# A change to a kernel

A Trainium2 kernel in Tile for eight cores. Each change is traced through the code before it is run; then its result is given, and at the end why.

## The inputs

From the reference program:

~~~python
D_MODEL = 1024
BATCH = 1
SEQ = 512
DEPTH = 2
GRID_W = 64
CTX_LEN = 256
EPS = 1e-6
N_REC = (DEPTH + 1) // 2
N_ATT = DEPTH // 2
A_HEADS = 4
A_KEY = 128
A_VAL = D_MODEL // (2 * A_HEADS)
A_QK = A_HEADS * A_KEY
A_V = A_HEADS * A_VAL
B_HEADS = 4
B_VAL = D_MODEL // (2 * B_HEADS)
B_KEY = B_VAL // 2
B_QK = B_HEADS * B_KEY
B_V = B_HEADS * B_VAL
B_GATE_RANK = 16
GLA_GATE_NORM = 16.0
LA_CHUNK = 32
REC_WIDTHS = (A_QK, A_QK, A_QK, A_V, A_V, B_QK, B_QK, B_V, B_GATE_RANK, B_GATE_RANK, B_V)
REC_IN = sum(REC_WIDTHS)
REC_OUT = A_V + B_V
C_HEAD_DIM = 64
C_HEADS = D_MODEL // C_HEAD_DIM
C_KV_HEADS = 4
C_Q = C_HEADS * C_HEAD_DIM
C_KV = C_KV_HEADS * C_HEAD_DIM
WINDOW = 128
ATT_BLOCK = 128
ROPE_BASE = 10000.0
FFN_HIDDEN = -(-(8 * D_MODEL) // (3 * 256)) * 256
kernel_name = 'hybrid_hgrn2_gla_swa_dit_block'
_drawn_inputs = setup_float32
def setup_float32(seed: int = 0) -> dict:
    key = jax.random.key(0)
    ks = jax.random.split(key, 19)
    def nrm(k, shape, fan_in, gain=1.0):
        return jax.random.normal(k, shape, jnp.float32) * (gain * fan_in ** -0.5)
    return {
        'x': jax.random.normal(ks[0], (BATCH, SEQ, D_MODEL), jnp.float32),
        'c': jax.random.normal(ks[1], (BATCH, D_MODEL), jnp.float32),
        'ctx': jax.random.normal(ks[2], (BATCH, CTX_LEN, D_MODEL), jnp.float32),
        'c_ctx': jax.random.normal(ks[3], (D_MODEL,), jnp.float32),
        'ada_w': nrm(ks[4], (DEPTH, D_MODEL, 6 * D_MODEL), D_MODEL, 0.5),
        'ada_b': 0.02 * jax.random.normal(ks[5], (DEPTH, 6 * D_MODEL), jnp.float32),
        'norm_g': 1.0 + 0.05 * jax.random.normal(ks[6], (DEPTH, 4, D_MODEL), jnp.float32),
        'rec_w_in': nrm(ks[7], (N_REC, D_MODEL, REC_IN), D_MODEL),
        'rec_w_out': nrm(ks[8], (N_REC, REC_OUT, D_MODEL), REC_OUT),
        'rec_lb_logits': 0.5 * jax.random.normal(ks[9], (N_REC + 1, 2, A_QK), jnp.float32),
        'rec_w_g2': nrm(ks[10], (N_REC, 2, B_GATE_RANK, B_QK), B_GATE_RANK),
        'rec_b_g2': 0.1 * jax.random.normal(ks[11], (N_REC, 2, B_QK), jnp.float32),
        'rec_gn_a': 1.0 + 0.05 * jax.random.normal(ks[12], (N_REC, A_VAL), jnp.float32),
        'rec_gn_b': 1.0 + 0.05 * jax.random.normal(ks[13], (N_REC, B_VAL), jnp.float32),
        'att_w_qkv': nrm(ks[14], (N_ATT, D_MODEL, C_Q + 2 * C_KV), D_MODEL),
        'att_w_o': nrm(ks[15], (N_ATT, C_Q, D_MODEL), C_Q),
        'att_sink': 0.5 * jax.random.normal(ks[16], (N_ATT, C_HEADS), jnp.float32),
        'ffn_w_in': nrm(ks[17], (DEPTH, D_MODEL, 2 * FFN_HIDDEN), D_MODEL),
        'ffn_w_out': nrm(ks[18], (DEPTH, FFN_HIDDEN, D_MODEL), FFN_HIDDEN),
    }
def setup_float32(seed=0):
    import zlib
    import numpy as np
    out = dict(_drawn_inputs(seed))
    spreads = {}
    factors = {'rec_lb_logits': 6.447,
     'rec_b_g2': 5.602,
     'rec_gn_a': 5.418,
     'rec_gn_b': 5.057,
     'att_sink': 8.0}
    for name, (base, spread) in spreads.items():
        noise = np.random.default_rng([zlib.crc32(name.encode()), seed]).standard_normal(out[name].shape)
        drawn = base * np.exp(spread * noise) if base else spread * noise
        out[name] = __import__('jax').numpy.asarray(drawn.astype(out[name].dtype))
    for name, factor in factors.items():
        out[name] = (out[name] * factor).astype(out[name].dtype)
    return out
def setup_inputs():
    return {k: jnp.asarray(v).astype(jnp.bfloat16) for k, v in setup_float32(0).items()}
~~~

## The kernel

This version passes the check below. Parts that the changes do not touch are left out, as marked.

~~~python
import numpy as np
import ml_dtypes
import concourse.bass as bass
from concourse import mybir
BF = mybir.dt.bfloat16
F32 = mybir.dt.float32
U16 = mybir.dt.uint16
A = mybir.AluOpType
AF = mybir.ActivationFunctionType
AX = mybir.AxisListType
G8 = [list(range(8))]
DBG = None
EPS = 1e-6
ALL = ("core_a", "core_b", "hbm")
PAIR = ("core_a", "core_b")
def input_shard_spec():
    return {
        "rec_lb_logits": (None, "hbm", PAIR),
        "rec_w_g2": (None, "hbm", None, PAIR),
        "rec_b_g2": (None, "hbm", PAIR),
        "ffn_w_out": (None, ALL, None),
    }
def bf(a):
    return np.ascontiguousarray(a).astype(ml_dtypes.bfloat16)
def make_consts():
    c = {}
    eye = np.eye(128, dtype=np.float32)
    c["perm"] = bf(np.stack([eye, eye[:, ::-1]]))
    sel = np.zeros((128, 64), np.float32)
    sel[64:, :] = np.eye(64)
    rot = np.zeros((128, 128), np.float32)
    for i in range(64):
        rot[2 * i + 1, 2 * i] = -1.0
        rot[2 * i, 2 * i + 1] = 1.0
    c["cst"] = bf(np.concatenate([eye, sel, rot], axis=1))
    j = np.arange(128)[:, None]
    i = np.arange(128)[None, :]
    m = ((j // 64 == i // 64) & (j <= i)).astype(np.uint16)
    c["cmask"] = np.ascontiguousarray(np.tile(m, (1, 6)))
    rst = np.ones((128, 768), np.float32)
    rst[:, ::64] = 0.0
    c["rst"] = bf(rst)
    t = np.arange(512)
    half = 32
    inv = 10000.0 ** (-np.arange(0, half, 2, dtype=np.float32) / half)
    row = (t // 64).astype(np.float32)
    col = (t % 64).astype(np.float32)
    ang = np.concatenate([row[:, None] * inv, col[:, None] * inv], axis=-1)
    f = (np.arange(128) % 64) // 2
    angT = ang.T[f]
# ... lines 51 to 76 left out
def kernel(tc, ins, outs):
    nc = tc.nc
    out = outs[0]
    pid = nc.partition_id()
    hh = pid >> 1
    d = pid & 1
    cst = {k: nc.inline_tensor(v, name="cst_" + k) for k, v in make_consts().items()}
    ds = bass.ds
    def dbg(name, ap, dt=F32):
        if DBG is None or not isinstance(DBG, dict):
            return
        t = nc.dram_tensor("dbg_" + name, list(ap.shape), dt)
        nc.gpsimd.dma_start(out=t[:], in_=ap)
        DBG[name] = "dbg_" + name
    with tc.sbuf_pool(name="w", bufs=1) as wp, \
            tc.psum_pool(name="p2", bufs=3) as p2, tc.psum_pool(name="p1", bufs=2) as pp1:
        order = tc.manual_schedule(engines={mybir.EngineType.Activation})
        order.__enter__()
        mix = tc.sbuf_pool(name="mix", bufs=1)
        mp = mix.__enter__()
        sp = mp
        def lnexp():
            nc.scalar.preload_act_table_set("natural_log_exp_and_others")
        def b2():
            return p2.tile([128, 2, 512], F32, name="b2")
        def b1():
            return pp1.tile([128, 512], F32, name="b1")
        def keep(rhs, n):
            ps = b1()
            for _ in range(n):
                nc.tensor.matmul(ps[:, 0:rhs.shape[-1]], lhsT=ident, rhs=rhs, start=True, stop=True)
        def hold(dst, src):
            nc.gpsimd.tensor_copy(dst, src)
        def nodep(i, group):
            tc.declare_no_dep(i.ins, group=group, reason="the slots written are distinct")
        def b2h():
            return p2.tile([128, 2, 1024], BF, name="b2h", tag="b2")
        def b1h():
            return pp1.tile([128, 1024], BF, name="b1h", tag="b1")
        ld = nc.sync.dma_start
        lnexp()
        cs = wp.tile([128, 320], BF, name="cs")
        ld(out=cs[:], in_=cst["cst"][:, :])
        smc = sp.tile([16, 128], BF, name="smc")
        ld(out=smc[0:8, :], in_=ins["c"][0, :].rearrange("(a b) -> a b", a=8))
        ld(out=smc[8:16, :], in_=ins["c_ctx"][:].rearrange("(a b) -> a b", a=8))
        sm = sp.tile([64, 128], BF, name="sm")
        ld(out=sm[:], in_=ins["norm_g"].rearrange("l n (a b) -> (l n a) b", b=128))
        ident = cs[:, 0:128]
        sel = cs[:, 128:192]
        rot = cs[:, 192:320]
        gld = nc.gpsimd.dma_start
        ald = nc.scalar.dma_start
        W = ins["rec_w_in"]
        ada = ins["ada_w"]
        adab = ins["ada_b"]
        aw0 = mp.tile([128, 8, 256], BF, name="aw0", tag="aw")
        ald(out=aw0[:], in_=ada[0, :, ds(pid * 256, 256)].rearrange("(k p) c -> p k c", p=128))
        ab0 = sp.tile([1, 256], BF, name="ab0")
        smb = sp.tile([32, 128], BF, name="smb", tag="kTB")
        nc.gpsimd.memset(smb[:], 0.0)
        wg2 = mp.tile([16, 128], BF, name="wg2")
        gld(out=wg2[:, 0:64], in_=ins["rec_w_g2"][0, 0, :, :])
        gld(out=wg2[:, 64:128], in_=ins["rec_w_g2"][0, 0, :, :])
        ald(out=ab0[:], in_=adab[0:1, ds(pid * 256, 256)])
        wlr = mp.tile([128, 8, 16], BF, name="wlr")
        ld(out=wlr[:], in_=W[0, :, ds(d * 16 + 3584, 16)].rearrange("(k p) c -> p k c", p=128))
        xu = wp.tile([128, 2, 6144], BF, name="xu", tag="wqkv")
# ... lines 145 to 148 left out
        perm = mp.tile([128, 128], BF, name="perm")
# ... lines 150 to 153 left out
        pb = wp.tile([128, 4], F32, name="pb")
# ... lines 155 to 161 left out
        def wcol(name, off, n):
            t = mp.tile([128, 8, n], BF, name=name)
            ld(out=t[:], in_=W[0, :, ds(off, n)].rearrange("(k p) c -> p k c", p=128))
            return t
        def wsl(off, n):
            return W[0, :, ds(off, n)].rearrange("(k p) c -> p k c", p=128)
        wz = wcol("wz", d * 512 + hh * 128 + 512, 128)
        wqk = mp.tile([128, 8, 128], BF, name="wqk")
        ld(out=wqk[:, :, 0:64], in_=wsl(hh * 64 + 2560, 64))
        ld(out=wqk[:, :, 64:128], in_=wsl(hh * 64 + 2816, 64))
        wq = wcol("wq", hh * 128, 128)
        xo = sp.tile([96, 1024], BF, name="xo")
        ld(out=xo[0:64, :], in_=ins["x"][0, ds(pid * 64, 64), :])
        ld(out=xo[64:96, :], in_=ins["ctx"][0, ds(pid * 32, 32), :])
        wv = mp.tile([128, 8, 256], BF, name="wv")
        ld(out=wv[:, :, 0:128], in_=wsl(hh * 128 + 1536, 128))
        ld(out=wv[:, :, 128:256], in_=wsl(hh * 128 + 3072, 128))
        cmask = mp.tile([128, 768], U16, name="cmask")
        ld(out=cmask[:], in_=cst["cmask"][:, :])
        rst = mp.tile([128, 768], BF, name="rst")
        ld(out=rst[:], in_=cst["rst"][:, :])
        ab1 = sp.tile([1, 512], BF, name="ab1")
        ld(out=ab1[:], in_=adab[0:1, ds(pid * 512 + 2048, 512)])
        ab2 = wp.tile([1, 768], BF, name="ab2")
        ld(out=ab2[:], in_=adab[1:2, ds(pid * 768, 768)])
        aw1 = mp.tile([128, 8, 512], BF, name="aw1", tag="aw")
        ld(out=aw1[:], in_=ada[0, :, ds(pid * 512 + 2048, 512)].rearrange("(k p) c -> p k c", p=128))
        wg = wp.tile([128, 8, 1024], BF, name="wg", tag="wg")
        ld(out=wg[:, :, 0:512], in_=W[0, :, 2048:2560].rearrange("(k p) c -> p k c", p=128))
        ld(out=wg[:, :, 512:1024], in_=W[0, :, 3616:4128].rearrange("(k p) c -> p k c", p=128))
        rope = wp.tile([128, 2, 64], F32, name="rope")
        ld(out=rope[:], in_=cst["rope"][ds(pid, 1), :, :, :].rearrange("a p c t -> (a p) c t"))
        amask = wp.tile([128, 642], BF, name="amask")
        ld(out=amask[:], in_=cst["amask"][ds(pid, 1), :, :].rearrange("a p c -> (a p) c"))
        snk = wp.tile([128, 8], BF, name="snk")
        sk = ins["att_sink"][0, :].rearrange("(r e) -> e r", e=2)
        for e in range(2):
            ld(out=snk[e * 64:(e + 1) * 64, :], in_=sk[e:e + 1, :].to_broadcast([64, 8]))
        wout = wp.tile([128, 8, 1024], BF, name="wout", tag="wout")
        ld(out=wout[:], in_=ins["rec_w_out"][0].rearrange("(k p) c -> p k c", p=128))
        def ffn_load(l, mark=None):
            wi = wp.tile([128, 8, 704], BF, name="wi%d" % l, tag="wi")
            if mark is not None:
                hold(wi[:, 0, 0:704:352], mark.to_broadcast([128, 2]))
            fi = ins["ffn_w_in"]
            ld(out=wi[:, :, 0:352], in_=fi[l, :, ds(pid * 352, 352)].rearrange("(k p) c -> p k c", p=128))
            ld(out=wi[:, :, 352:704], in_=fi[l, :, ds(pid * 352 + 2816, 352)].rearrange("(k p) c -> p k c", p=128))
            return wi
        def ffn_load_out(l, mark=None):
            wo = wp.tile([128, 3, 1024], BF, name="wo%d" % l, tag="wo")
            if mark is not None:
                hold(wo[:, 0:3:2, 0:1], mark.unsqueeze(1).to_broadcast([128, 2, 1]))
            ld(out=wo[:, 0:2, :], in_=ins["ffn_w_out"][l, 0:256, :].rearrange("(k p) c -> p k c", p=128))
            ld(out=wo[0:96, 2, :], in_=ins["ffn_w_out"][l, 256:352, :])
            return wo
        ones = wp.tile([128, 128], BF, name="ones")
        nc.vector.memset(ones[:], 1.0)
        zer = wp.tile([128, 128], BF, name="zer")
        nc.vector.memset(zer[:], 0.0)
        man = tc.manual_schedule(engines={mybir.EngineType.DVE})
        man.__enter__()
        pman = tc.manual_schedule(engines={mybir.EngineType.PE})
        pman.__enter__()
        def warm(n):
            ps = b2()
            for _ in range(n):
                nc.tensor.matmul(ps[:, 0, 0:128], lhsT=zer[:], rhs=ones[:], start=True, stop=True)
        warm(34)
        smp = b1h()
        nc.tensor.transpose(smp[:, 0:16], smc[:], ident[0:16, 0:16])
        warm(30)
        e0 = sp.tile([128, 16], F32, name="e0")
# ... lines 234 to 236 left out
        s16 = wp.tile([128, 2, 8], BF, name="s16")
        nc.vector.tensor_tensor(s16[:].rearrange("p a b -> p (a b)"), smp[:, 0:16], e0[:], A.mult)
        def mods_mm(ps, parts):
            i = 0
            for (aw, ab, n, name) in parts:
                for c in range(n):
                    for k in range(8):
                        nc.tensor.matmul(ps[:, 2 * i:2 * i + 2], lhsT=aw[:, k, c * 128:(c + 1) * 128], rhs=s16[:, :, k],
                                         start=(k == 0), stop=False)
                    nc.tensor.matmul(ps[:, 2 * i:2 * i + 2], lhsT=ab[0:1, c * 128:(c + 1) * 128], rhs=ones[0:1, 0:2],
                                     start=False, stop=True)
                    i += 1
            return ps
        def mods_copy(ps, parts):
            o = 2 * sum(p[2] for p in parts)
            mo = wp.tile([128, o], F32, name="mo" + parts[0][3])
            nc.vector.tensor_copy(mo[:], ps[:, 0:o])
            return mo
        def mods_send(mo, parts):
            o = 0
            views, sent = [], []
            for (aw, ab, n, name) in parts:
                al = wp.tile([128, 8, 2 * n], F32, name="ma" + name)
                sent.append((al, o, n))
                views.append(al[:].rearrange("p r (i v) -> p (r i) v", v=2))
                o += n
            alls = [al[:] for (al, _, _) in sent]
            with tc.collective(replica_groups=G8, shared_outs=alls, sems=1) as cc:
                (sem,) = cc.sems
                inc = 0
                for (al, o, n) in sent:
                    inc = inc + cc.remote_dma_broadcast_einops(al[:], mo[:, 2 * o:2 * (o + n)], remote_sem=sem, repeat="R p f -> S p R f")
                cc.wait_inc(sem, inc, acquire=alls)
            return views
        def ng(l, n):
            return smt[:, (l * 4 + n) * 8:(l * 4 + n) * 8 + 8]
        def bc(ap, n):
            return ap.unsqueeze(2).to_broadcast([ap.shape[0], ap.shape[1], n])
        def gscale(sc, g, name, add1):
            t = wp.tile([128, 8, 2], F32, name=name)
            nc.vector.scalar_tensor_tensor(t[:], sc, 1.0 if add1 else 0.0, bc(g, 2), A.add, A.mult)
            return t
        def expand(src, name, n, pool=None, tag=None):
            t = (pool or wp).tile([128, 8, n], BF, name=name, tag="ex" + (tag or name))
            nc.gpsimd.tensor_copy(t[:, :, 0:64], src[:, :, 0:1].to_broadcast([128, 8, 64]))
            if n > 64:
                nc.gpsimd.tensor_copy(t[:, :, 64:96], src[:, :, 1:2].to_broadcast([128, 8, 32]))
            return t
        p0a = [(aw0, ab0, 2, "0a")]
        mo_ = mods_copy(mods_mm(b1(), p0a), p0a)
        (m0a,) = mods_send(mo_, p0a)
        lrp = b1h()
        for k in range(8):
            nc.tensor.transpose(lrp[0:16, k * 128:(k + 1) * 128], wlr[:, k, :], ident)
        smp2 = b2h()
        nc.tensor.transpose(smp2[:, 0, 16:80], sm[:], ident[0:64, 0:64])
        warm(14)
        smt = wp.tile([128, 96], F32, name="smt")
        wlrT = mp.tile([16, 1024], BF, name="wlrT", tag="v")
        nc.vector.tensor_copy(wlrT[:], lrp[0:16, :])
        ss = sp.tile([128, 8], F32, name="ss")
        rs = sp.tile([128, 8], F32, name="rs")
        def sqa(t):
            jk = sp.tile([128, 1024], BF, name="jk", tag="STA")
            nc.scalar.activation(jk[:], x_sb[:, t, :], AF.Square, accum_out=ss[:, t:t + 1])
        def sqv(t):
            jk2 = sp.tile([128, 1024], BF, name="jk2", tag="STB")
            nc.vector.scalar_tensor_tensor(jk2[:], x_sb[:, t, :], 1.0, x_sb[:, t, :], A.mult, A.mult, accum_out=ss[:, t:t + 1])
        def rms(t):
            nc.scalar.activation(rs[:, t:t + 2], ss[:, t:t + 2], AF.Ln, scale=1.0 / 1024, bias=eps)
            nc.scalar.activation(rs[:, t:t + 2], rs[:, t:t + 2], AF.Exp, scale=-0.5)
        sqa(0)
        sqv(1)
        sqa(2)
        nc.scalar.copy(smt[:, 0:64], smp2[:, 0, 16:80])
        lgp = b2()
        for k in range(8):
            nc.tensor.matmul(lgp[:, k // 4, (k % 4) * 128:(k % 4 + 1) * 128], lhsT=wlrT[:, k * 128:(k + 1) * 128], rhs=wg2[:], start=True, stop=True)
        wgl = mp.tile([128, 8, 128], BF, name="wgl", tag="EB")
        nc.scalar.copy(wgl[:].rearrange("p (a k) c -> p a (k c)", a=2), lgp[:])
        rms(0)
        keep(aw0[:, 0, :], 11)
        smp3 = b1h()
        nc.tensor.transpose(smp3[:, 0:32], smb[:], ident[0:32, 0:32])
        tl = [b2h(), b2h(), b2h(), b1h(), b1h()]
        up = [tl[k // 2][:, k % 2, :] if k < 6 else tl[k - 3] for k in range(8)]
        for g in range(3):
            t = 2 * g
            if g == 0:
                sqv(3)
                rms(2)
                nc.scalar.copy(smt[:, 80:96], smp3[:, 0:16])
                sqa(4)
            if g == 2:
                jk3 = sp.tile([128, 1024], BF, name="jk3", tag="STB")
                nc.vector.scalar_tensor_tensor(jk3[:, 0:512], x_sb[:, 5, 0:512], 1.0, x_sb[:, 5, 0:512], A.mult, A.mult, accum_out=ss[:, 5:6])
                jk4 = sp.tile([128, 1024], BF, name="jk4", tag="STA")
# ... lines 334 to 336 left out
                lbt = sp.tile([128, 4], F32, name="lbt")
# ... lines 338 to 349 left out
        for k in range(8):
            ps = up[k]
            if k in (2, 3, 6):
                nc.scalar.activation(uT[:, k, 0:256], ps[:, 0:256], AF.Identity, bias=B0[:, k, 1:2], scale=A0[:, k, 1:2])
                nc.scalar.activation(uT[:, k, 256:768], ps[:, 256:768], AF.Identity, bias=B0[:, k, 0:1], scale=A0[:, k, 0:1])
            else:
                nc.vector.tensor_scalar(uT[:, k, 0:256], ps[:, 0:256], A0[:, k, 1:2], B0[:, k, 1:2], A.mult, A.add)
                nc.vector.tensor_scalar(uT[:, k, 256:768], ps[:, 256:768], A0[:, k, 0:1], B0[:, k, 0:1], A.mult, A.add)
# ... lines 358 to 362 left out
        nbg = wp.tile([128, 1], F32, name="nbg")
        nc.vector.tensor_scalar(nbg[:], smt[:, 84:85], -1.0, None, A.mult)
        aw2 = xu[:, 0, :].rearrange("p (k c) -> p k c", k=8)
        ld(out=aw2, in_=ada[1, :, ds(pid * 768, 768)].rearrange("(k p) c -> p k c", p=128))
        dbg("uT", uT, BF)
        def t2(name, dt=F32, n=384, tag=None):
            return sp.tile([128, 2, n], dt, name=name, tag=tag or name)
        def fl(t):
            return t[:].rearrange("p a b -> p (a b)")
        gman = tc.manual_schedule(engines={mybir.EngineType.Pool})
        gman.__enter__()
        def pmm(ps, w, g, m=128, ks=range(8)):
            for k in ks:
                nc.tensor.matmul(ps[0:m, g, 0:384], lhsT=w[:, k, :], rhs=uT[:, k, g * 384:(g + 1) * 384],
                                 start=(k == 0), stop=(k == 7))
        def vproj(g):
            ps = b1()
            for e in range(2):
                t = 2 * g + e
                for k in range(8):
                    nc.tensor.matmul(ps[:, e * 256:(e + 1) * 256], lhsT=uT[:, k, t * 128:(t + 1) * 128], rhs=wv[:, k, :],
                                     start=(k == 0), stop=(k == 7))
            return ps
        def vevac(g, ps):
            h = slice(2 * g, 2 * g + 2)
            nc.scalar.copy(v[:, h, :].rearrange("p a b -> p (a b)"), ps[:])
            nc.gpsimd.tensor_copy(vm[0:64, h, 0, :], v[0:64, h])
            nc.gpsimd.tensor_copy(vm[64:128, h, 1, :], v[64:128, h])
        def scan(src, name):
            b = sp.tile([128, 12, 64], F32, name="b" + name, tag="ta")
            nc.vector.tensor_tensor_scan(b[:].rearrange("p a b -> p (a b)"), rst[:], fl(src), 0.0, A.mult, A.add)
            c = sp.tile([128, 12, 64], F32, name="c" + name)
            nc.vector.tensor_tensor(c[:], b[:], b[:, :, 31:32].to_broadcast([128, 12, 64]), A.subtract)
            dd = sp.tile([128, 12], F32, name="d" + name)
            nc.vector.tensor_tensor(dd[:, 0:11], c[:, 0:11, 63], b[:, 1:12, 31], A.add)
            return c, dd
        so = sp.tile([96, 4], F32, name="so")
        jo = sp.tile([96, 1024], BF, name="jo", tag="sq")
# ... lines 401 to 403 left out
        for (ps, w) in ((zp, wz), (xp, wgl)):
# ... lines 405 to 422 left out
        vm = mp.tile([128, 6, 2, 256], BF, name="vm")
        nc.gpsimd.memset(vm[:], 0.0)
        Rall = sp.tile([128, 2, 12, 128], BF, name="Rall")
        for a in range(2):
            nc.gpsimd.memset(Rall[:, a, 0, :], 0.0)
        ST = {}
# ... lines 429 to 431 left out
        ka = t2("ka", BF)
        nc.vector.tensor_scalar(ka[:], sg[:], lbm1, oml, A.mult, A.add)
        cA, dA = scan(lf, "A")
        v = mp.tile([128, 6, 256], BF, name="v", tag="v")
# ... lines 436 to 442 left out
        EB = t2("EB", BF)
        DA = sp.tile([128, 12], F32, name="DA")
        DB = sp.tile([128, 12], F32, name="DB")
# ... lines 446 to 450 left out
        kB = sp.tile([64, 2, 384], BF, name="kB")
        kTA = sp.tile([128, 6, 128], BF, name="kTA", tag="kTA")
        kTB = sp.tile([128, 6, 64], BF, name="kTB", tag="kTB")
# ... lines 454 to 463 left out
        xon = sp.tile([96, 1024], BF, name="xon", tag="sq")
# ... lines 465 to 469 left out
        R = {"A": Rall[:, 0], "B": Rall[:, 1]}
        Q = {}
        U = {}
        def updates(base, nm, kd, kT, vo):
            ps = b2() if base == 0 else pp1.tile([128, 1, 512], F32, name="b1u", tag="b1")
            for t in range(base, min(base + 4, 6)):
                o = t - base
                nc.tensor.matmul(ps[0:kd, o // 2, (o % 2) * 256:(o % 2 + 1) * 256].rearrange("p (a b) -> p a b", b=128),
                                 lhsT=kT[:, t, :], rhs=vm[:, t, :, vo:vo + 128], start=True, stop=True)
            U[nm, base] = ps
        def chain(n, which="AB"):
            base = 0 if n < 8 else 4
            o = n - base * 2
            for (nm, kd, kT, D, vo) in heads:
# ... lines 484 to 486 left out
                q = sp.tile([128, 128], F32, name="Q" + nm, bufs=4 if nm == "A" else 3)
# ... lines 488 to 496 left out
        def score_mm(kd, kk, qq, w=0):
            ps = b2()
            for i in range(w):
                nc.tensor.matmul(ps[:, i % 2, 384:512], lhsT=ident, rhs=wv[:, 0, 0:128], start=True, stop=True)
            for t in range(6):
                g, o = t // 3, (t % 3) * 128
                nc.tensor.matmul(ps[:, g, o:o + 128], lhsT=kk[0:kd, g, o:o + 128], rhs=qq[0:kd, g, o:o + 128], start=True, stop=True)
            return ps
        def score_mask(nm, ps):
            nc.vector.copy_predicated(ST[nm][:], cmask[:].rearrange("p (a b) -> p a b", a=2), ps[:, :, 0:384])
# ... lines 507 to 516 left out
        uo = sp.tile([128, 8, 96], BF, name="uo")
        ut = sp.tile([128, 8, 96], BF, name="ut", tag="qs")
        nc.scalar.copy(ut[:].rearrange("p a b -> p (a b)"), pso[:, 0:768])
        for (lo, hi, vv) in ((0, 64, 0), (64, 96, 1)):
            n = hi - lo
            nc.gpsimd.tensor_tensor(uo[:, :, lo:hi], ut[:, :, lo:hi], A0[:, :, vv:vv + 1].to_broadcast([128, 8, n]), A.mult)
            nc.gpsimd.tensor_tensor(uo[:, :, lo:hi], uo[:, :, lo:hi], B0[:, :, vv:vv + 1].to_broadcast([128, 8, n]), A.add)
        qp = b2()
        pmm(qp, wq, 0)
        tb = b1h()
        for t in range(6):
            nc.tensor.transpose(tb[:, t * 128:(t + 1) * 128], fl(qkB)[:, t * 128:(t + 1) * 128], ident)
        nc.scalar.copy(kTB[:], tb[:, 0:768].rearrange("p (a b) -> p a b", b=128)[:, :, 64:128])
        nc.scalar.preload_act_table(AF.Silu)
        pmm(qp, wq, 1)
# ... lines 532 to 545 left out
        for g in range(2):
            nc.tensor.matmul(pk[0:64, g, 0:384], lhsT=sel, rhs=qkB[:, g, :], start=True, stop=True)
        nc.scalar.copy(kB[:], pk[0:64, :, 0:384])
        sA = score_mm(128, ki, qd, 4)
        chain(2, "B")
# ... lines 551 to 565 left out
        st = sp.tile([128, 8, 192], BF, name="st")
        oo = [b2(), b2()]
        for _ in range(12):
            nc.tensor.matmul(oo[0][:, 0, 0:384], lhsT=ident, rhs=wv[:, 0:2, :].rearrange("p a b -> p (a b)")[:, 0:384], start=True, stop=True)
        qs_ = {"A": qd, "B": qkB}
        def odst(t, a):
            if t < 2:
                return oo[t][:, 1, a * 128:(a + 1) * 128]
            return oo[(t - 2) // 2][:, 0, a * 256 + (t % 2) * 128:a * 256 + (t % 2 + 1) * 128]
        for t in range(6):
            for a, (nm, kd, kT, D, vo) in enumerate(heads):
                g, o = t // 3, (t % 3) * 128
                nc.tensor.matmul(odst(t, a), lhsT=v[:, t, vo:vo + 128], rhs=ST[nm][:, g, o:o + 128], start=True, stop=False)
# ... lines 579 to 581 left out
        for i in range(2):
            cp = nc.scalar.copy if i == 0 else nc.vector.tensor_copy
            for (lo, n, src) in ((0, 32, oo[i][:, 1, 0:256]), (64, 64, oo[i][:, 0, :])):
                cp(st[:, 4 * i:4 * i + 4, lo:lo + 2 * n].rearrange("p b (a t) -> p b a t", a=2), src.rearrange("p (a b t) -> p b a t", a=2, t=n))
        rvs_ = [sp.tile([128, 8, 192], BF, name="rv%d" % i) for i in range(2)]
        with tc.collective(replica_groups=G8, shared_outs=[rvs_[0][:], rvs_[1][:]], sems=1) as cc:
            inc = cc.remote_dma_broadcast_einops(rvs_[0][:], st[:], remote_sem=cc.sems[0], rearrange="R p S f -> S p R f")
            inc = inc + cc.remote_dma_broadcast_einops(rvs_[1][:], st[:, ::-1, :], remote_sem=cc.sems[0], rearrange="R p S f -> S p R f")
            cc.wait_inc(cc.sems[0], inc, acquire=[rvs_[0][:], rvs_[1][:]])
        (m0b,) = mods_send(mo0, p0b)
        gp = b2()
        for i in range(8):
            nc.tensor.matmul(gp[:, i % 2, 384:512], lhsT=ident, rhs=wg[:, 0, 0:128], start=True, stop=True)
        for f in range(8):
            for k in range(8):
                nc.tensor.matmul(gp[:, f // 4, (f % 4) * 96:(f % 4 + 1) * 96], lhsT=wg[:, k, f * 128:(f + 1) * 128], rhs=uo[:, k, :],
                                 start=(k == 0), stop=(k == 7))
        gs = t2("gs", tag="ta")
        nc.scalar.activation(gs[:], gp[:, :, 0:384], AF.Silu)
        lnexp()
        X = wp.tile([128, 8, 96], F32, name="X")
        xt = b1h()
        for k in range(8):
            nc.tensor.transpose(xt[:, k * 96:(k + 1) * 96], xo[:, k * 128:(k + 1) * 128], ident[0:96, 0:96])
        mo1 = wp.tile([128, 12], F32, name="mo1")
        mps = mods_mm(b1(), [(aw2[:, :, 0:384], ab2[:, 0:384], 3, "1a")])
        gman.__exit__(None, None, None)
        yo = sp.tile([128, 8, 96], F32, name="yo", tag="tf")
        ysq = sp.tile([128, 2, 384], BF, name="ysq", tag="EB")
        rr = t2("rr", tag="tg")
        yg = t2("yg", tag="te")
        yT = sp.tile([128, 8, 96], BF, name="yT", tag="qs")
        yof = yo[:].rearrange("p (a f) t -> p a (f t)", a=2)
        gn = b2()
        for a in range(2):
# ... lines 617 to 623 left out
            for i in range((2, 6)[a]):
                nc.tensor.matmul(wb[:, i % 2, :], lhsT=ident, rhs=wg[:, 0, 0:512], start=True, stop=True)
        wqkv = wp.tile([128, 8, 1536], BF, name="wqkv", tag="wqkv")
        wi0 = ffn_load(0, yo[:, 0, 0:1])
# ... lines 628 to 632 left out
        for a in range(2):
            nc.vector.tensor_tensor(yT[:, 4 * a:4 * a + 4, :].rearrange("p f t -> p (f t)"), yg[:, a, :], rr[:, a, :], A.mult)
        nc.scalar.copy(X[:].rearrange("p a b -> p (a b)"), xt[:, 0:768])
        nc.vector.tensor_copy(mo1[:, 0:6], mps[:, 0:6])
        M1 = gscale(m0b[:, 0:8, :], ng(0, 1), "M1", False)
# ... lines 638 to 648 left out
        def rstd(src, n, name):
            ps = b1()
            for k in range(8):
                nc.tensor.matmul(ps[:, 0:n], lhsT=ones[:], rhs=src[:, k * n:(k + 1) * n], start=(k == 0), stop=(k == 7))
            r0 = sp.tile([128, n], F32, name="rsl" + name)
            r = sp.tile([128, n], BF, name="rst" + name)
            nc.scalar.activation(r0[:], ps[:, 0:n], AF.Ln, scale=1.0 / 1024, bias=eps)
            nc.scalar.activation(r[:], r0[:], AF.Exp, scale=-0.5)
            return r[:].unsqueeze(1).to_broadcast([128, 8, n])
        def resid(ps, n, Mx, Xin, name, dt=F32, mid=None):
            s = sp.tile([128, 8, n], BF, name="rsq")
            w = sp.tile([128, 8, n], BF, name="rw")
            w2 = sp.tile([128, 8, n], BF, name="rw2")
            Xn = wp.tile([128, 8, n], dt, name="X" + name)
            fh = lambda t, i: t[:, 4 * i:4 * i + 4, :].rearrange("p f t -> p (f t)")
            for i in range(2):
                nc.scalar.activation(fh(s, i), ps[i][:, 0, 0:4 * n], AF.Square)
            for i in range(2):
                nc.vector.tensor_tensor(fh(w, i), ps[i][:, 0, 0:4 * n], fh(Mx, i), A.mult)
            r = rstd(s[:].rearrange("p a b -> p (a b)"), n, name + "a")
            if mid is not None:
                fin = mid()
            if dt == F32:
                keep(w[:, 4:8, :].rearrange("p a b -> p (a b)"), 7 if mid is None else 8)
            for i in range(2):
                h = slice(4 * i, 4 * i + 4)
                nc.vector.tensor_tensor(w2[:, h], w[:, h], r[:, h], A.mult)
            for i in range(2):
                h = slice(4 * i, 4 * i + 4)
                nc.vector.tensor_tensor(Xn[:, h], Xin[:, h], w2[:, h], A.add)
            if mid is not None:
                fin()
            return Xn
        def norm(Xn, n, Ax, Bx, name):
            s = sp.tile([128, 8, n], BF, name="nsq")
            w = sp.tile([128, 8, n], BF, name="nw")
            w2 = sp.tile([128, 8, n], BF, name="nw2")
            hs = sp.tile([128, 8, n], BF, name="h" + name)
            for i in range(2):
                h = slice(4 * i, 4 * i + 4)
                nc.scalar.activation(s[:, h], Xn[:, h], AF.Square)
                nc.vector.tensor_tensor(w[:, h], Xn[:, h], Ax[:, h], A.mult)
            r = rstd(s[:].rearrange("p a b -> p (a b)"), n, name + "b")
            keep(w[:, 4:8, :].rearrange("p a b -> p (a b)"), 6)
            for i in range(2):
                h = slice(4 * i, 4 * i + 4)
                nc.vector.tensor_tensor(w2[:, h], w[:, h], r[:, h], A.mult)
                if name != "1":
                    nc.vector.tensor_tensor(hs[:, h], w2[:, h], Bx[:, h], A.add)
            for i in range(2 if name == "1" else 0):
                h = slice(4 * i, 4 * i + 4)
                nc.vector.tensor_tensor(hs[:, h], w2[:, h], Bx[:, h], A.add)
            return hs
        def ffn(h, n, wi, wo, name, after=None, extra=None):
            hp = ((0, 2), (2, 4), (4, 8))
            nh = len(hp)
            ha = [sp.tile([128, 8, b - a, n], BF, name="ha%s%d" % (name, a), tag="ha%d" % a) for (a, b) in hp]
            more = [] if extra is None else [extra[0][:]]
            with tc.collective(replica_groups=G8, shared_outs=[x[:] for x in ha] + more, sems=nh + len(more)) as cc:
                incs = []
                for i, (ka, kz) in enumerate(hp):
                    incs.append(cc.remote_dma_broadcast_einops(ha[i][:].rearrange("p r k t -> p r (k t)"),
                                                               h[:, ka:kz, :].rearrange("p k t -> p (k t)"),
                                                               remote_sem=cc.sems[i], repeat="R p f -> S p R f"))
                if more:
                    inc2 = cc.remote_dma_broadcast_einops(extra[0][:], extra[1][:], remote_sem=cc.sems[nh], repeat="R p f -> S p R f")
                for i in range(nh):
                    cc.wait_inc(cc.sems[i], incs[i], acquire=[ha[i][:]])
                if more:
                    cc.wait_inc(cc.sems[nh], inc2, acquire=more)
            ng_, rg = (2, 4) if n == 96 else (1, 8)
            N = rg * n
            nc.scalar.preload_act_table(AF.Silu)
            keep(h[:, 0:4, :].rearrange("p a b -> p (a b)"), 10 if n == 96 else 8)
            act = sp.tile([128, 3, 8 * n], BF, name="act" + name, tag="act")
            for m in range(3):
                mw = 128 if m < 2 else 96
                gps = [b2() for _ in range(2)]
                for gr in ([[0, 1]] if m == 0 and ng_ == 2 else [[g] for g in range(ng_)]):
                    for kh, (ka, kz) in enumerate(hp):
                        for (ps, off) in ((gps[0], 0), (gps[1], 352)):
                            for g in gr:
                                for k in range(ka, kz):
                                    nc.tensor.matmul(ps[0:mw, g, 0:N].rearrange("p (r t) -> p r t", t=n), lhsT=wi[:, k, off + m * 128:off + m * 128 + mw],
                                                     rhs=ha[kh][:, g * rg:(g + 1) * rg, k - ka, :], start=(k == 0), stop=(k == 7))
                for g in range(ng_):
                    sl = sp.tile([128, N], BF, name="sl" + name, tag="sl", bufs=3)
# ... lines 736 to 742 left out
            for (lo, hi) in pieces:
                Ps.append(sp.tile([128, 8, hi - lo, n], BF, name="P%s%d" % (name, lo), tag="P%d" % lo))
                rvs.append(sp.tile([128, 8, (hi - lo) * n], BF, name="rv%s%d" % (name, lo), tag="rv%d" % lo))
            alls = [rv[:] for rv in rvs]
            with tc.collective(replica_groups=G8, shared_outs=alls, sems=4) as cc:
                incs = []
                for c, (lo, hi) in enumerate(pieces):
                    P = Ps[c]
                    for dt in range(lo, hi):
                        sp2 = dt == 7
                        if sp2:
                            hN = 4 * n
                            pss_ = [b1()[:, 0:hN], b1()[:, 0:hN]]
                        else:
                            ps = b2()
                            hN = N
                            pss_ = [ps[:, g, 0:N] for g in range(ng_)]
                        for g, pg in enumerate(pss_):
                            for m in range(3):
                                mw = 128 if m < 2 else 96
                                nc.tensor.matmul(pg, lhsT=wo[0:mw, m, dt * 128:(dt + 1) * 128], rhs=act[0:mw, m, g * hN:(g + 1) * hN],
                                                 start=(m == 0), stop=(m == 2))
                        if sp2:
                            for g, cp in enumerate((nc.scalar.copy, nc.vector.tensor_copy)):
                                cp(P[:, 4 * g:4 * g + 4, dt - lo, :], pss_[g].rearrange("p (b t) -> p b t", t=n))
                            continue
                        o = P[:, :, dt - lo, :].rearrange("p (a b) t -> p a b t", a=ng_)
                        i = ps[:, 0:ng_, 0:N].rearrange("p a (b t) -> p a b t", t=n)
                        if dt % 2 == 0:
                            nc.scalar.copy(o, i)
                        else:
                            nc.vector.tensor_copy(o, i)
                    incs.append(cc.remote_dma_broadcast_einops(rvs[c][:], P[:].rearrange("p r q t -> p r (q t)"), remote_sem=cc.sems[c],
                                                               rearrange="R p S f -> S p R f"))
                for c in range(4):
                    cc.wait_inc(cc.sems[c], incs[c], acquire=[rvs[c][:]])
            yps = [b2(), b2()]
            for c, (lo, hi) in enumerate(pieces):
                o = (lo % 4) * n
                if c == 1:
                    keep(act[:, 0, 0:384], 4)
                for r in range(8):
                    nc.tensor.matmul(yps[lo // 4][:, 0, o:o + (hi - lo) * n], lhsT=ident, rhs=rvs[c][:, r, :], start=(r == 0), stop=(r == 7))
            return yps
        def mods1b():
            ps = mods_mm(b1(), [(aw2[:, :, 384:768], ab2[:, 384:768], 3, "1b")])
            return lambda: nc.vector.tensor_copy(mo1[:, 6:12], ps[:, 0:6])
# ... lines 790 to 793 left out
        sp = fp
        dbg("X1", X1[:])
        rq = fp.tile([128, 4, 2, 128], BF, name="rq")
        nc.gpsimd.memset(rq[:], 0.0)
        am0 = fp.tile([128, 8, 321], BF, name="am0")
        nc.gpsimd.tensor_copy(am0[:, :, 0:320], amask[:, 0:320].unsqueeze(1).to_broadcast([128, 8, 320]))
        nc.gpsimd.tensor_copy(am0[:, :, 320:321], snk[:].unsqueeze(2))
        h0 = norm(X1, 96, A2x, B2x, "0")
        wao = wp.tile([128, 8, 1024], BF, name="wao", tag="wout")
        def load_wao(mark):
            hold(wao[:, 0:8:4, 0:1], mark.unsqueeze(1).to_broadcast([128, 2, 1]))
            ao = ins["att_w_o"][0].rearrange("(p two j e) c -> p two e j c", p=2, two=2, j=4)
            for p in range(2):
                for e in range(2):
                    ld(out=wao[e * 64:(e + 1) * 64, p * 4:(p + 1) * 4, :], in_=ao[p, e])
        ma1 = wp.tile([128, 8, 12], F32, name="ma1")
        m1 = ma1[:].rearrange("p r (i v) -> p (r i) v", v=2)
        lay = {}
        def after0(mark):
            hold(wqkv[:, 0, 0:1], mark)
            ld(out=wqkv[:], in_=ins["att_w_qkv"][0].rearrange("(k p) c -> p k c", p=128))
            load_wao(mark)
            A3 = gscale(m1[:, 8:16, :], ng(1, 0), "A3", True)
            M3 = gscale(m1[:, 16:24, :], ng(1, 1), "M3", False)
            A4 = gscale(m1[:, 32:40, :], ng(1, 2), "A4", True)
            lay["M4"] = gscale(m1[:, 40:48, :], ng(1, 3), "M4", False)
            lay["x"] = (expand(A3, "A3x", 96), expand(m1[:, 0:8, :], "B3x", 96),
                        expand(M3, "M3x", 64, wp, "M1x"), expand(A4, "A4x", 64, wp, "A2x"), expand(m1[:, 24:32, :], "B4x", 64, wp, "B2x"))
# ... lines 822 to 824 left out
        wqp = wp.tile([128, 8, 1024], BF, name="wqp", tag="wg")
        for p in range(2):
            for e in range(2):
                nc.vector.tensor_copy(wqp[:, :, p * 512:(p + 1) * 512].rearrange("p k (j two e) -> p k j two e", two=2, e=64)[:, :, :, e, :],
                                      wqkv[:, :, (2 * p + e) * 256:(2 * p + e + 1) * 256].rearrange("p k (j e) -> p k j e", e=64))
        X2 = resid(f0, 96, M2x, X1[:], "2")
        M4x = expand(M4, "M4x", 64, wp, "M2x")
        h1 = norm(X2, 96, A3x, B3x, "1")
        kvp = b1()
        for f in range(4):
            for k in range(8):
                nc.tensor.matmul(kvp[:, f * 96:(f + 1) * 96], lhsT=wqkv[:, k, 1024 + f * 128:1024 + (f + 1) * 128], rhs=h1[:, k, :],
                                 start=(k == 0), stop=(k == 7))
        qp = b2()
        def qproj(f):
            for k in range(8):
                nc.tensor.matmul(qp[:, 0, f * 64:(f + 1) * 64], lhsT=wqp[:, k, f * 128:(f + 1) * 128], rhs=h1[:, k, 0:64], start=(k == 0), stop=(k == 7))
        qproj(0)
        qproj(1)
        qb = sp.tile([128, 8, 64], BF, name="qb")
        kvl = sp.tile([128, 4, 64], BF, name="kvl")
        kvc = sp.tile([128, 4, 32], BF, name="kvc")
        kb = sp.tile([128, 2, 64], BF, name="kb")
# ... lines 848 to 850 left out
        k1 = sp.tile([128, 2, 64], F32, name="k1")
        k2 = sp.tile([128, 2, 64], F32, name="k2")
        nc.vector.tensor_copy(kb[:], kvp[:, 0:2, 0:64])
        nc.vector.tensor_copy(kvl[:, 2:4, :], kvp[:, 2:4, 0:64])
        nc.scalar.copy(kvc[:], kvp[:, :, 64:96])
        swk = b1()
        nc.tensor.matmul(swk[:, 0:128], lhsT=rot, rhs=kb[:].rearrange("p a b -> p (a b)"), start=True, stop=True)
        for f in range(2, 8):
            qproj(f)
        nc.vector.tensor_tensor(k1[:], kb[:], cosb(2), A.mult)
        nc.vector.tensor_tensor(k2[:], swk[:, 0:128].rearrange("p (a b) -> p a b", b=64), sinb(2), A.mult)
        nc.vector.tensor_tensor(kvl[:, 0:2, :], k1[:], k2[:], A.add)
        nc.scalar.mul(qb[:].rearrange("p a b -> p (a b)"), qp[:, 0, :], 0.125)
        sw = b2()
        nc.tensor.matmul(sw[:, 0, :], lhsT=rot, rhs=qb[:].rearrange("p a b -> p (a b)"), start=True, stop=True)
        keep(qb[:].rearrange("p a b -> p (a b)"), 4)
        KL = fp.tile([128, 4, 8, 64], BF, name="KL")
        KC = fp.tile([128, 4, 8, 32], BF, name="KC")
        with tc.collective(replica_groups=G8, shared_outs=[KL[:], KC[:]], sems=1) as cc:
            (s,) = cc.sems
            inc = cc.remote_dma_broadcast_einops(KC[:], kvc[:], remote_sem=s, repeat="R p f t -> S p f R t")
            inc = inc + cc.remote_dma_broadcast_einops(KL[:], kvl[:], remote_sem=s, repeat="R p f t -> S p f R t")
            cc.wait_inc(s, inc, acquire=[KL[:], KC[:]])
        q1 = sp.tile([128, 8, 64], F32, name="q1")
        q2 = sp.tile([128, 8, 64], F32, name="q2")
        nc.gpsimd.tensor_tensor(q1[:], qb[:], cosb(8), A.mult)
        nc.vector.tensor_tensor(q2[:], sw[:, 0, :].rearrange("p (a b) -> p a b", b=64), sinb(8), A.mult)
        for b in range(2):
            pr = slice(b * 64, b * 64 + 64)
            nc.vector.tensor_tensor(rq[pr, :, b].rearrange("p c (a t) -> p c a t", a=2), q1[pr].rearrange("p (c a) t -> p c a t", a=2),
                                    q2[pr].rearrange("p (c a) t -> p c a t", a=2), A.add)
        half = nc.s_assert_within(pid >> 2, 0, 1)
        def kwin(f, lo, n):
            return KL[:, f].rearrange("p r t -> p (r t)")[:, ds(half * 128 + lo, n)]
        Vr = fp.tile([128, 2, 5, 128], BF, name="Vr")
        Vl = fp.tile([128, 2, 5, 128], BF, name="Vl")
        nc.gpsimd.tensor_copy(Vl[:, :, 0:3, :].rearrange("p f a b -> p f (a b)"),
                              KL[:, 2:4].rearrange("p f r t -> p f (r t)")[:, :, ds(half * 128, 384)])
        nc.gpsimd.tensor_copy(Vl[:, :, 3:5, :].rearrange("p f a b -> p f (a b)"), KC[:, 2:4].rearrange("p f r t -> p f (r t)"))
        nm = sp.tile([128, 8], F32, name="nm")
        dn = sp.tile([128, 8], F32, name="dn")
        rd = sp.tile([128, 8], F32, name="rd")
        oT = sp.tile([128, 2, 256], BF, name="oT")
        Kl = fp.tile([128, 2, 640], BF, name="Kl")
        nc.scalar.copy(Kl[:, :, 0:384], KL[:, 0:2].rearrange("p f r t -> p f (r t)")[:, :, ds(half * 128, 384)])
        nc.vector.tensor_copy(Kl[:, :, 384:640], KC[:, 0:2].rearrange("p f r t -> p f (r t)"))
        def hd(r):
            g, jj = r // 2, r % 2
            return g // 2, slice((g % 2) * 64, (g % 2) * 64 + 64), jj
        wi1 = ffn_load(1, Kl[:, 0, 0:1])
        wo1 = ffn_load_out(1, Kl[:, 0, 0:1])
        Pqs, pss = {}, {}
        def att_scores(r):
            p = hd(r)[0]
            lt = rq[:, 2 * p + r % 2, (r // 2) % 2, :]
            ps = b2()
            for b in range(2):
                nc.tensor.matmul(ps[:, b, 0:321], lhsT=ident, rhs=am0[:, r, :] if b == 0 else amask[:, 321:642], start=True, stop=False)
                nc.tensor.matmul(ps[:, b, 0:320], lhsT=lt, rhs=Kl[:, p, b * 320:(b + 1) * 320], start=False, stop=True)
            sc = slice(r, r + 1)
            nc.vector.reduce_max(nm[:, sc], ps[:, :, 0:321], axis=AX.XY, negate=True)
            pss[r] = ps
        def att_exp(r):
            sc = slice(r, r + 1)
            Pqs[r] = sp.tile([128, 2, 321], BF, name="Pq", bufs=4)
            nc.scalar.activation(Pqs[r][:], pss[r][:, :, 0:321], AF.Exp, bias=nm[:, sc], accum_out=dn[:, sc])
        Pns, PTs, pts, pvs = {}, {}, {}, {}
        def att_rd(r):
            nc.vector.reciprocal(rd[:, r:r + 1], dn[:, r:r + 1])
        def att_norm(r):
            sc = slice(r, r + 1)
            Pns[r] = sp.tile([128, 2, 320], BF, name="Pn", bufs=3)
            nc.vector.tensor_scalar(Pns[r][:], Pqs[r][:, :, 0:320], rd[:, sc], None, A.mult)
        def att_transpose(r):
            pts[r] = b1h()
            for kt in range(5):
                nc.tensor.transpose(pts[r][:, kt * 128:(kt + 1) * 128], Pns[r][:].rearrange("p a b -> p (a b)")[:, kt * 128:(kt + 1) * 128], ident)
        def att_evac(r):
            PTs[r] = sp.tile([128, 640], BF, name="PT", bufs=3)
            (nc.scalar.copy if r % 2 == 0 else nc.vector.tensor_copy)(PTs[r][:], pts[r][:, 0:640])
        def att_values(r):
            p = hd(r)[0]
            pvs[r] = b1()
            for kt in range(5):
                nc.tensor.matmul(pvs[r][:, 0:128], lhsT=Vr[:, p, kt, :], rhs=PTs[r][:, kt * 128:(kt + 1) * 128], start=(kt == 0), stop=(kt == 4))
        def att_out(r):
            p, pr, jj = hd(r)
            nc.scalar.copy(oT[pr, p, jj * 128:(jj + 1) * 128], pvs[r][pr, 0:128])
        ya = []
        def outproj(fs):
            if fs[0] == 0:
                for i in range(2):
                    ya.append(b2())
                    nc.tensor.matmul(ya[i][:, 0, 0:256], lhsT=zer[:], rhs=wao[:, 0, 0:256], start=True, stop=False)
            for dt in range(8):
                for f in fs:
                    nc.tensor.matmul(ya[dt // 4][:, 0, (dt % 4) * 64:(dt % 4 + 1) * 64], lhsT=wao[:, f, dt * 128:(dt + 1) * 128],
                                     rhs=oT[:, f // 4, (f % 4) * 64:(f % 4 + 1) * 64], start=False, stop=(f == 7 and dt % 4 == 3))
        def vtrans(f):
            ps = b1h()
            for kt in range(5):
                nc.tensor.transpose(ps[:, kt * 128:(kt + 1) * 128], Vl[:, f, kt, :], ident)
            nc.scalar.copy(Vr[:, f].rearrange("p a b -> p (a b)"), ps[:, 0:640])
        att_scores(0)
        vtrans(0)
        att_scores(1)
        att_exp(0)
        att_scores(2)
        att_exp(1)
        att_rd(0)
        att_norm(0)
        for r in range(9):
            if r + 3 < 8:
                att_scores(r + 3)
            if r < 8:
                att_transpose(r)
            if r + 2 < 8:
                att_exp(r + 2)
            if r + 1 < 8:
                att_rd(r + 1)
            if r < 8:
                att_evac(r)
            if r + 1 < 8:
                att_norm(r + 1)
            if r >= 1:
                att_values(r - 1)
                att_out(r - 1)
            if r == 0:
                vtrans(1)
            if r == 5:
                outproj((0, 1))
            if r == 6:
                outproj((2, 3))
        outproj((4, 5))
        outproj((6, 7))
        X3 = resid(ya, 64, M3x, X2[:, :, 0:64], "3")
        dbg("X3", X3[:])
        h2 = norm(X3, 64, A4x, B4x, "2")
        f1 = ffn(h2, 64, wi1, wo1, "f1")
        X4 = resid(f1, 64, M4x, X3[:], "4", BF)
        op = ((0, 2), (2, 4), (4, 8))
        fa = [wp.tile([64, 8, (kz - ka) * 128], BF, name="fa%d" % ka, tag=("wi", "wqkv", "wg")[i]) for i, (ka, kz) in enumerate(op)]
        with tc.collective(replica_groups=G8, shared_outs=[f[:] for f in fa], sems=3) as cc:
            incs = []
            for i, (ka, kz) in enumerate(op):
                c = (kz - ka) * 128
                ps = b1h()
                for k in range(ka, kz):
                    nc.tensor.transpose(ps[0:64, (k - ka) * 128:(k - ka + 1) * 128], X4[:, k, :], ident)
                fo = sp.tile([64, c], BF, name="fo%d" % i)
                (nc.vector.tensor_copy if i == 1 else nc.scalar.copy)(fo[:], ps[0:64, 0:c])
                incs.append(cc.remote_dma_broadcast_einops(fa[i][:], fo[:], remote_sem=cc.sems[i], repeat="R p f -> S p R f"))
            for i in range(3):
                cc.wait_inc(cc.sems[i], incs[i], acquire=[fa[i][:]])
        for i, (ka, kz) in enumerate(op):
            (ld, nc.scalar.dma_start, ld)[i](out=out[0].rearrange("(r t) c -> t r c", t=64)[:, :, ka * 128:kz * 128], in_=fa[i][:])
        late.__exit__(None, None, None)
        pman.__exit__(None, None, None)
        man.__exit__(None, None, None)
        order.__exit__(None, None, None)
~~~

## The check

Each version is built for the chip and then run in the instruction-level simulator with its race detector on. The run must end, and the outputs must be finite and agree with the reference within bounds. A version can fail by a data race, a semaphore race, a deadlock, NaN or inf, wrong values, a read of memory that it has not written, or a refusal by the build. The simulator fills memory that was never written with NaN and refuses most reads of bytes that still belong to an earlier tile. Tile gives a tile its slot at its first write; tiles of one tag take their slots in the order in which the code first writes them, while other ready work may be reordered; a deadlock over slots is found when the kernel is built.

## Change 1, to the kernel above

~~~diff
--- before.py
+++ after.py
@@ -2,6 +2,7 @@
 import ml_dtypes
 import concourse.bass as bass
 from concourse import mybir
+from concourse.libnrt import PhysicalAddress, get_dma_mask_from_physical, logical_to_physical_core_id
 BF = mybir.dt.bfloat16
 F32 = mybir.dt.float32
 U16 = mybir.dt.uint16
@@ -990,18 +991,27 @@
         X4 = resid(f1, 64, M4x, X3[:], "4", BF)
         op = ((0, 2), (2, 4), (4, 8))
         fa = [wp.tile([64, 8, (kz - ka) * 128], BF, name="fa%d" % ka, tag=("wi", "wqkv", "wg")[i]) for i, (ka, kz) in enumerate(op)]
+        fos = []
+        for i, (ka, kz) in enumerate(op):
+            c = (kz - ka) * 128
+            ps = b1h()
+            for k in range(ka, kz):
+                nc.tensor.transpose(ps[0:64, (k - ka) * 128:(k - ka + 1) * 128], X4[:, k, :], ident)
+            fo = sp.tile([64, c], BF, name="fo%d" % i)
+            (nc.vector.tensor_copy if i == 1 else nc.scalar.copy)(fo[:], ps[0:64, 0:c])
+            fos.append(fo)
         with tc.collective(replica_groups=G8, shared_outs=[f[:] for f in fa], sems=3) as cc:
-            incs = []
-            for i, (ka, kz) in enumerate(op):
-                c = (kz - ka) * 128
-                ps = b1h()
-                for k in range(ka, kz):
-                    nc.tensor.transpose(ps[0:64, (k - ka) * 128:(k - ka + 1) * 128], X4[:, k, :], ident)
-                fo = sp.tile([64, c], BF, name="fo%d" % i)
-                (nc.vector.tensor_copy if i == 1 else nc.scalar.copy)(fo[:], ps[0:64, 0:c])
-                incs.append(cc.remote_dma_broadcast_einops(fa[i][:], fo[:], remote_sem=cc.sems[i], repeat="R p f -> S p R f"))
-            for i in range(3):
-                cc.wait_inc(cc.sems[i], incs[i], acquire=[fa[i][:]])
+            for arm in tc.SwitchCoreId([mybir.EngineType.Pool], n=128):
+                me = arm.logical % 8
+                root = arm.logical - me
+                phys = [logical_to_physical_core_id(root + r) for r in range(8)]
+                masks = [get_dma_mask_from_physical(p, phys[0]) for p in phys]
+                dst = PhysicalAddress.from_phys(phys[0])
+                for i in range(3):
+                    cc.remote_dma(fa[i][:, me, :], fos[i][:], remote_sem=cc.sems[i], pid=dst.pnc, routing_id=dst.rid, dma_engine_mask=masks[me])
+                if me == 0:
+                    for i in range(3):
+                        cc.wait_inc(cc.sems[i], sum(bin(m).count("1") for m in masks), acquire=[fa[i][:]])
         for i, (ka, kz) in enumerate(op):
             (ld, nc.scalar.dma_start, ld)[i](out=out[0].rearrange("(r t) c -> t r c", t=64)[:, :, ka * 128:kz * 128], in_=fa[i][:])
         late.__exit__(None, None, None)
~~~

### Trace

1. Hunks in order.
- Import hunk: adds `PhysicalAddress`, `get_dma_mask_from_physical` and `logical_to_physical_core_id`. No buffers.
- Hoisted loop: the `b1h()` tiles (tag `b1`, 2 slots), the transposes of `X4` and the copies into `fo0`, `fo1`, `fo2` move ahead of `with tc.collective`. The `fo` tiles are kept in `fos`.
- Collective body: three `remote_dma_broadcast_einops` calls and three unconditional `wait_inc` calls go. In their place is a `SwitchCoreId` over Pool with 128 arms. Each arm issues three `cc.remote_dma` calls into `fa[i][:, me, :]` on core `phys[0]`, and waits only under `if me == 0`.
- Unchanged and following: the three output DMAs that read `fa[i][:]`.

2. Hoisted loop, by hand.
- Trip 0: k = 0, 1 write `ps[0:64, 0:256]` and ACT copies 256 columns to `fo0`. Trip 1: k = 2, 3, with DVE writing `fo1`. Trip 2: k = 4..7 fill 512 columns, and ACT writes `fo2`.
- Does the third `b1h` tile lock up with two slots? Its slot is freed by an earlier `b1` reader, at worst the copy into `fo0`, which needs only transposes 0 and 1. The PE, ACT and DVE orders are those of the old loop, so no cycle arises.
- Shapes: `X4[:, k, :]` is [128, 64] BF, and its transpose is [64, 128] BF into PSUM. Each group has an even run of bf16 starting on a 4-byte boundary, which the Trainium skill's PSUM page gives as the case where every element lands at its own address. `fo` is in SBUF, so the DMA source is legal.

3. Names. `fos[i]` is appended after its copy and read in every arm, so Tile sees writer before reader. The three `fo` names have distinct default tags (the variable is `fo`, names `fo%d`; if they shared one tag, three live tiles could matter). The passing code names them the same way but used them one at a time. With a shared one-buffer tag the first write of `fo1` would wait for the release of `fo0`, whose reader now comes after all three copies. Is that a deadlock? The kernel itself answers about the naming rule: `rvs_ = [sp.tile(..., name="rv%d" % i) for i in range(2)]` makes two tiles in the same way, both live in one collective, in a pool with `bufs=1`. Names given explicitly therefore separate the slots. Closed.

4. Arm arithmetic. For logical 0: `me` = 0, `root` = 0. For logical 5: `me` = 5, `root` = 0. For logical 127: `me` = 7, `root` = 120. In a group at root 0, `phys` lists cores 0..7, and `dst` is always `phys[0]`. So every one of the eight cores sends its 64 rows to one core. On core 0, row blocks r = 0..7 of `fa[i]` are written by the eight senders, itself included. Widths per r: 256, 256, 512 elements, matching `fo0`, `fo1`, `fo2`. The union over r covers all of core 0's `fa[i]`.

5. Wait value on core 0. Each sender passes `dma_engine_mask=masks[me]`, and the wait on `cc.sems[i]` is the sum of set bits over all eight masks. Each `sems[i]` receives only transfer i from each sender. If each engine of the mask posts one, the total is met only when all engines of all eight senders have finished. The Trainium skill's DMA page says each participating engine's last descriptor is a strongly ordered +1 that lands after that engine's data, and that only the full count means all data landed. Whether `remote_dma` adds exactly one per mask bit is not settled by a printed line. On core 0 no fault is shown.

6. May a sender overwrite core 0's slots while they are still read? `fa0` takes tag `wi`, `fa2` tag `wqkv`, `fa4` tag `wg`. Earlier holders are `wi1`, `wqkv` and `wqp`. All have readers before `X4`. All eight cores still enter `tc.collective(... shared_outs=[f[:] for f in fa] ...)` as before, and that is where the slots are offered to peers. No order was removed there.

7. Cores 1 to 7: who writes `fa` there? Before, `repeat="R p f -> S p R f"` sent every core's block to every core, so each core's `fa[i]` held eight blocks, and every core executed `cc.wait_inc(..., acquire=[fa[i][:]])`. Now the destination is `dst`, built from `phys[0]`, for every sender. Take core 5: it sends to core 0, and no line in any arm targets core 5. Its `fa0`, `fa2` and `fa4` receive zero bytes. Its arm also has no `wait_inc`, so nothing is acquired.

8. Are those bytes read on core 5? The output loop is outside the switch:
`(ld, nc.scalar.dma_start, ld)[i](out=out[0].rearrange(...)[:, :, ka * 128:kz * 128], in_=fa[i][:])`.
It has no condition on the core. Core 5 reads 64 partitions × 4096 bytes of `fa0`, 4096 of `fa2` and 8192 of `fa4`.

9. What lies there? The slots are shared by tag, so `fa0` sits over the first bytes of `wi1` (8 × 704 × 2 = 11264 bytes per partition), `fa2` over `wqkv` (24576 bytes) and `fa4` over `wqp` (16384 bytes). Each of these was written on core 5. The read therefore meets bytes of an earlier tile, and the check says the simulator refuses most such reads. It is not memory left at NaN, so a non-finite result is not the first sign.

10. Does any line close this? Declaring `fa` in `shared_outs` writes no bytes by itself. The only `acquire` lies behind `if me == 0`. If the declaration alone counted as handing the bytes over, core 5 would copy old weights to its own `out`. That would matter only if a non-root core's `out` is compared, which no printed line settles. The read itself stays in the program on seven of eight cores either way.

11. Race on those cores? There is no incoming write to cores 1..7, so the output read has no competing access there. On core 0 the wait precedes the read on the Pool queue, and the acquire gives Tile the dependency for the SP and ACT DMAs.

12. Weighing. Step 8 holds on every schedule: seven cores read `fa` tiles that nothing wrote, over slots last holding `wi1`, `wqkv` and `wqp`. Less certain are the per-bit semaphore count and the builder's acceptance of a wait that exists only in some arms. The forecast is a refusal of the read of another tile's bytes at the final output DMAs on a non-root core. A pass would need the simulator to treat `shared_outs` as delivered and only core 0's output to be compared.

Verdict before the run: it reads memory that it has not written, or goes out of bounds (chance of passing: 24 in 100).

### Result

The version read memory that it had not written, or went out of bounds.

~~~text
concourse.bass_interp.WorkerFailure: Worker process crashed during simulation: 2 (exit code 1), 3 (exit code 1), 4 (exit code 1), 5 (exit code 1), 6 (exit code 1), 7 (exit code 1), 8 (exit code 1)
Worker 2 raised RuntimeError: Attempt to read data for sbuf tensor fa0_2356 (id: 265) accessed memory that's potentially conflicting with
- wi1_1780 (line 204, id: 206)
(The other workers' errors are in this exception's `raised`, and on stderr.)
~~~

## Trying a fix

Steps 7 to 9 found this. Workers 2 to 8, counted from one, match the seven non-root cores; worker 2's `fa0_2356` still overlies `wi1_1780`, allocated at line 204. The output copies must run only where `me == 0`, after the acquired counts; broadcasting would undo the root-only gather.

~~~diff
--- before.py
+++ after.py
@@ -1013,6 +1013,6 @@
                     for i in range(3):
                         cc.wait_inc(cc.sems[i], sum(bin(m).count("1") for m in masks), acquire=[fa[i][:]])
-        for i, (ka, kz) in enumerate(op):
-            (ld, nc.scalar.dma_start, ld)[i](out=out[0].rearrange("(r t) c -> t r c", t=64)[:, :, ka * 128:kz * 128], in_=fa[i][:])
+                    for i, (ka, kz) in enumerate(op):
+                        nc.gpsimd.dma_start(out=out[0].rearrange("(r t) c -> t r c", t=64)[:, :, ka * 128:kz * 128], in_=fa[i][:])
         late.__exit__(None, None, None)
         pman.__exit__(None, None, None)
~~~

Only the root arms now read `fa0`, `fa2` and `fa4`, each copy waiting for that arm's count, so no core reads a slot that nobody filled. The copies move to Pool because the switch covers Pool alone. The main risk is that the outputs of the seven other cores, now unwritten, are compared too. Smaller risks are the count per mask bit and the builder's handling of a DMA in an arm. The root's own traffic gives a moderate chance. Chance of passing: 58 in 100.

The patched version passed the check.

The run confirms the cause and shows that the check passes though no line on the seven non-root cores now writes `out`. It also bears out the mask-bit totals, waits kept in the root arms and a DMA inside an arm, in the simulator; the patched version was not run on a chip. The patch cures the fault and keeps the gather to one root. It gives up the output on seven cores and the use of the SP and ACT queues for the output copies.

## Why change 1 failed

The check's text gives the rule: most reads of bytes that still belong to an earlier tile are refused. Before the change, `repeat="R p f -> S p R f"` pushed every core's rows into `fa` on all cores, and each core's output reads waited through `acquire=`. That write on every core protected the unconditional output loop.

On a chip the seven cores of the failing version would likely copy stale weights to `out`, with no competing write shown, and the check passes without real data from them. So likely only the checker objects (not run).

The trace in hindsight. The forecast was right; what decided it was step 7's finding that no send targets core 5, with steps 8 and 9.

False, step 11: "the wait precedes the read on the Pool queue". `cc.wait_inc` by default executes nothing and holds no engine; in the failing version the reads of `fa` run on SP and ACT, and they wait for the count themselves because of `acquire=`. Step 7's "every core executed `cc.wait_inc`" has the same fault: each core declared it. Its "so nothing is acquired" is also false: the join after the arms pads the other arms up to the root's total, so output reads after it depend on that count on every core; what the seven cores lack is a write of the bytes.

The patched version keeps the same mask total and the waits in the root arms, so its pass settles both doubts of step 12 as far as the simulator goes. It also answers the question left in step 10: the check passes with no output written on the non-root cores.

To carry over. When an all-core broadcast becomes a send to one root, check every later read of the receive tiles that still runs on the other cores: without a write there, a tile over a reused tag still holds the earlier tile's bytes and the simulator refuses the read.
